# A change to a kernel

A Trainium2 kernel in Tile. Each change is traced through the code before it is run; then its result is given, and at the end why.

## The inputs

From the reference program:

~~~python
D_MODEL = 1024
BATCH = 1
SEQ = 256
DEPTH = 2
N_MIXERS = 2
N_ATTN_LAYERS = (DEPTH + 1) // 2
N_SSM_LAYERS = DEPTH // 2
HEAD_DIM = 64
N_HEADS = D_MODEL // (2 * HEAD_DIM)
Q_BLOCK = 128
REL_BUCKETS = 32
REL_MAX_DIST = 128
GROUP_CH = 16
GROUPS = D_MODEL // GROUP_CH
SSM_STATE = 64
SSM_CHUNK = 128
D_FF = 2816
FFN_RESIDUAL = 0.5
PLE_DIM = 256
N_NORMS = 8
RMS_EPS = 1e-6
NEG_INF = -1e30
kernel_name = "hybrid_diffattn_s5_macaron_trunk"
~~~

The reference program's inputs, by name, type and shape:

~~~text
x: float32 [1, 256, 1024]
p: float32 [2, 1, 256, 256]
norm_g: float32 [2, 8, 1024]
ffn_w_in: float32 [2, 2, 1024, 5632]
ffn_w_out: float32 [2, 2, 2816, 1024]
attn_w_qkv: float32 [1, 1024, 3072]
attn_w_o: float32 [1, 1024, 1024]
attn_lam: float32 [1, 4, 64]
attn_subln_g: float32 [1, 128]
rel_bias: float32 [32, 16]
ssm_lam_re: float32 [1, 64, 64]
ssm_lam_im: float32 [1, 64, 64]
ssm_log_dt: float32 [1, 64]
ssm_b_re: float32 [1, 64, 64, 16]
ssm_b_im: float32 [1, 64, 64, 16]
ssm_c_re: float32 [1, 64, 16, 64]
ssm_c_im: float32 [1, 64, 16, 64]
ssm_d: float32 [1, 1024]
ssm_w_glu: float32 [1, 1024, 2048]
ssm_b_glu: float32 [1, 2048]
ple_w_proj: float32 [2, 256, 1024]
ple_w_gate: float32 [2, 1024, 1024]
~~~

## The kernel

This version passes the check below. Parts that the changes do not touch are left out, as marked.

~~~python
import math
from contextlib import ExitStack, nullcontext
import concourse.bass as bass
import concourse.tile as tile
from concourse import mybir
from concourse.masks import make_identity
from concourse._compat import with_exitstack
F32 = mybir.dt.float32
F32R = mybir.dt.float32r
BF16 = mybir.dt.bfloat16
AF = mybir.ActivationFunctionType
ALU = mybir.AluOpType
AX = mybir.AxisListType
P = 128
D = 1024
KT = D // P
FF = 2816
FT = FF // P
NB = 9
OPT = {'a2h': 0,
 'at': {'attn': [3, 1], 'f00': [3, 2], 'f01': [6, 2], 'f11': [3, 2], 'glu': [3, 2], 'ple0': [4, 2]},
 'banks': {'000': 1, '001': 0, '020': 2, '021': 1, '140': 1, '141': 1, '160': 2, '161': 1},
# ... lines 23 to 36 left out
 'pt2': [1, 2],
# ... lines 38 to 47 left out
 'wait2': {},
 'xpr': [[1, 2, 3], []]}
LAG = 5
PJ_AT = OPT.get("pj", 6)
QKV_ORDER = [tuple(a) for a in OPT.get("order", [(0, 0), (1, 0), (0, 1), (1, 1), (2, 0), (2, 1)])]
LAG = OPT.get("lag", LAG)
EPS = 1e-6
NEG_INF = -1e30
MAGIC = 1.5 * 2.0 ** 23
TWO_PI = (6.28125, 0.0019350051879882812, 3.019916050561733e-07)
LN2 = (0.693145751953125, 1.4286068203094172e-06)
PRE_OFFSET = [800] * 7 + [0]
ACC = 4
SSM_OFFSET = OPT.get("ssm", 300)
HEAD_OFFSET = 300
STAGES = [("ffn", 0, 0), ("attn",), ("ffn", 0, 1), ("ple", 0),
          ("ffn", 1, 0), ("ssm",), ("ffn", 1, 1), ("ple", 1)]
TABLE_EVERY = OPT.get("every", 3)
LAMBDA_INIT = 0.8 - 0.6 * math.exp(0.0)
def bucket_ranges(n_buckets=32, max_dist=128, n=256):
    exact = n_buckets // 2
    of = []
    for d in range(n):
        if d < exact:
            of.append(d)
        else:
            large = exact + int(math.log(d / exact) / math.log(max_dist / exact) * (n_buckets - exact))
            of.append(min(large, n_buckets - 1))
    return [(of.index(b), n - of[::-1].index(b)) for b in range(n_buckets)]
class Weights:
    def __init__(self, nc, raw_pool, split_pool, specs):
        self.nc, self.raw_pool, self.split_pool = nc, raw_pool, split_pool
        self.specs, self.tiles, self.next = specs, {}, 0
        self.order = nullcontext
        self.limit = len(specs)
        self.hold = (nullcontext, nullcontext)
        self.on_pool = set()
        self.pending = []
        self.split_limit = len(specs)
        self.raws = 3
    def advance(self, upto, force=-1):
        nc = self.nc
        self.flush(force)
        while self.next < min(upto, len(self.specs), self.limit) and len(self.pending) < self.raws:
# ... lines 92 to 94 left out
            if shape is None:
                pair = [self.split_pool.tile([P, 1024], F32, tag=tag, name=f"{tag}{n}") for tag in ("hi", "lo")]
# ... lines 97 to 101 left out
            raw = self.raw_pool.tile([P, 1024], F32, tag="raw", name=f"raw{n}")
# ... lines 103 to 109 left out
    def flush(self, force):
        nc = self.nc
        while self.pending and self.pending[0][0] < max(self.split_limit, force + 1):
            n, raw = self.pending.pop(0)
            hi = self.split_pool.tile([P, 1024], F32R, tag="hi", name=f"hi{n}")
            lo = self.split_pool.tile([P, 1024], F32R, tag="lo", name=f"lo{n}")
            with self.hold[0]():
                nc.scalar.copy(hi, raw)
            with self.hold[1]():
                (nc.gpsimd if n in self.on_pool else nc.vector).tensor_tensor(lo, raw, hi.bitcast(F32), ALU.subtract)
            self.tiles[n] = (hi, lo)
NAMES = ["x", "p", "norm_g", "ffn_w_in", "ffn_w_out", "attn_w_qkv", "attn_w_o", "attn_lam", "attn_subln_g", "rel_bias",
# ... lines 122 to 124 left out
def trunk(ctx, tc, x, p, norm_g, ffn_w_in, ffn_w_out, attn_w_qkv, attn_w_o, attn_lam, attn_subln_g,
# ... lines 126 to 129 left out
    const = ctx.enter_context(tc.tile_pool(name="const", bufs=1))
    raw_pool = ctx.enter_context(tc.tile_pool(name="raw", bufs=3))
    split_pool = ctx.enter_context(tc.tile_pool(name="split", bufs=NB))
    act_pool = ctx.enter_context(tc.tile_pool(name="act", bufs=1))
    big_pool = ctx.enter_context(tc.tile_pool(name="big", bufs=1))
    work = ctx.enter_context(tc.tile_pool(name="work", bufs=2))
    small = ctx.enter_context(tc.tile_pool(name="small", bufs=4))
    dram = ctx.enter_context(tc.tile_pool(name="dram", bufs=1, space=bass.MemoryType.DRAM))
    ps_acc = ctx.enter_context(tc.tile_pool(name="ps_acc", bufs=ACC, space=bass.MemoryType.PSUM))
    ps_tr = ctx.enter_context(tc.tile_pool(name="ps_tr", bufs=2, space=bass.MemoryType.PSUM))
    ps_extra = {}
    def extra_banks(name):
        if "cm" in ps_extra:
            ps_extra["cm"].__exit__(None, None, None)
        ps_extra["cm"] = tc.tile_pool(name=name, bufs=1, space=bass.MemoryType.PSUM)
        ps_extra["pool"] = ps_extra["cm"].__enter__()
    def bank(tag, name):
        return ps_extra["pool"].tile([P, 512], F32, tag=tag, name=name)
    extra_banks("ps_attn")
    attn_pool_cm = tc.tile_pool(name="attn", bufs=2)
    ident = const.tile([P, P], F32, name="ident")
    make_identity(nc, ident)
    neg_half = const.tile([P, 8], F32, name="neg_half")
    nc.gpsimd.memset(neg_half, -0.5)
    xs = []
    for b in range(2):
        xb = const.tile([P, D], F32, name=f"x{b}")
# ... lines 157 to 159 left out
    g_nat = work.tile([P, P], F32, tag="gnat", name="g_nat", bufs=1)
    nc.scalar.dma_start(g_nat, norm_g.rearrange("i n (k c) -> (i n k) c", c=P))
    g_ps = ps_tr.tile([P, 512], F32, tag="tr", name="g_ps")
    nc.tensor.transpose(g_ps[:, :P], g_nat, ident)
    gT = const.tile([P, P], F32, name="gT")
    nc.vector.tensor_copy(gT, g_ps[:, :P])
    def gcol(i, n, k):
        j = (i * 8 + n) * KT + k
        return gT[:, j:j + 1]
    specs = []
    def unit(src, *shape):
        specs.append((src, shape))
        return len(specs) - 1
    def pair(a, b):
        specs.append(((a, b), None))
        return len(specs) - 1
# ... lines 176 to 188 left out
    def ple_units(i):
        return [unit(ple_w_gate[i, k * P:(k + 1) * P, :], 1024) for k in range(KT)]
    pp_d = dram.tile([2, 2, P, 512], F32, name="pp_d")
    def proj_units(i):
        return [unit(ple_w_proj[i, k * P:(k + 1) * P, :], 1024) for k in range(2)]
    def attn_units():
        qkv = []
        for n, (part, grp) in enumerate(QKV_ORDER):
            if n == PJ_AT:
                pj = proj_units(0)
            col = part * D + grp * 512
            qkv.append([unit(attn_w_qkv[0, kp * 256:(kp + 1) * 256, col:col + 512].rearrange(
                "(k p) n -> p k n", p=P), 2, 512) for kp in range(4)])
        if PJ_AT > 5:
            pj = proj_units(0)
        return qkv, pj, [unit(attn_w_o[0, k * P:(k + 1) * P, :], 1024) for k in range(KT)]
    if any(st[0] == "ssm" for st in stages):
        v_d = dram.tile([8, P, 1024], F32, name="v_d")
        o_d = dram.tile([8, P, 2, 512], F32, name="o_d")
        m_d = dram.tile([16, 64, 15, 16], F32, name="m_d")
        u_d = dram.tile([2, 2, P, 512], F32, name="u_d")
        t_d = dram.tile([P, 8, 1024], F32, name="t_d")
    def ssm_units():
        pj = proj_units(1)
        vs = [pair(v_d[2 * pr], v_d[2 * pr + 1]) for pr in range(2, 4)]
        tos = [pair(t_d[:, gp], o_d[gp].rearrange("p e x -> p (e x)")) for gp in range(8)]
        glu = []
        for c in range(2):
            for part in (1, 0):
                col = part * D + c * 512
                glu.append([unit(ssm_w_glu[0, kp * 256:(kp + 1) * 256, col:col + 512].rearrange(
                    "(k p) n -> p k n", p=P), 2, 512) for kp in range(4)])
        return pj, vs, tos, glu
# ... lines 222 to 231 left out
    W = Weights(nc, raw_pool, split_pool, specs)
# ... lines 233 to 236 left out
    def flat(u):
        return [u] if isinstance(u, int) else [a for e in u for a in flat(e)]
# ... lines 239 to 243 left out
    def take(b, n):
        W.advance(min(used[1] + NB, n + NB), n)
        used[b] = n + 1 if b == 1 else used[b]
        if b == 1:
            used[1] = n
        return W.tiles[n]
    marks = {}
    def after_transposes(b, key, left):
        at, step = OPT["at"].get(key, (0, 1))
        n = (at - left) // step + 1 if at else 0
        if b == 0 or n <= 0 or not marks.get(0):
            return nullcontext()
        return tc.issue_after(marks[0][min(2 * n, KT) - 1])
    def mm3(out_ap, st_hi, st_lo, w_hi, w_lo, start, stop):
        nc.tensor.matmul(out_ap, st_hi, w_hi, start=start, stop=False)
        nc.tensor.matmul(out_ap, st_hi, w_lo, start=False, stop=False)
        nc.tensor.matmul(out_ap, st_lo, w_hi, start=False, stop=stop)
    def urgent(key, which):
        return tc.high_priority(offset=100) if key in OPT[which] else nullcontext()
    def rsqrt_of(parts, eps, name):
        v = small.tile([P, 1], F32, tag="rs_v", name=f"v_{name}")
        if len(parts) == 2:
            nc.gpsimd.tensor_scalar(v, parts[0], parts[1], eps, ALU.add, ALU.add)
        else:
            nc.gpsimd.tensor_scalar(v, parts[0], eps, None, ALU.add)
        r = small.tile([P, 1], F32, tag="rs_r", name=f"r_{name}")
        nc.gpsimd.tensor_tensor(r, v, neg_half[:, 0:1], ALU.pow)
        return r
    def split_T(psum, hi, lo, scale):
        return (nc.scalar.activation(hi, psum, AF.Copy, scale=scale).ins,
                nc.vector.scalar_tensor_tensor(lo, psum, scale, hi.bitcast(F32), ALU.mult, ALU.subtract).ins)
    def split_plain(psum, hi, lo):
        nc.scalar.copy(hi, psum)
        nc.vector.tensor_tensor(lo, psum, hi.bitcast(F32), ALU.subtract)
    def pre_norm(b, i, n):
        xb = xs[b]
        hi = act_pool.tile([P, KT, P], F32R, tag=f"xT_hi{b}", name=f"xThi{i}{n}{b}")
        lo = act_pool.tile([P, KT, P], F32R, tag=f"xT_lo{b}", name=f"xTlo{i}{n}{b}")
        extra = OPT["banks"].get(f"{i}{n}{b}", 0)
        pts = [bank(f"a{j}", f"xT_ps{i}{n}{b}{j + 2}") for j in range(2)] if extra else []
        if extra < 2:
            pts = [ps_tr.tile([P, 512], F32, tag="tr", name=f"xT_ps{i}{n}{b}{j}") for j in range(2)] + pts
# ... lines 286 to 298 left out
        junk = work.tile([P, D], BF16, tag="sg", name=f"junk{i}{n}{b}")
        ss = small.tile([P, 1], F32, tag="ss", name=f"ss{i}{n}{b}")
# ... lines 301 to 304 left out
    def load_gain(i, n):
        t = work.tile([P, D], F32, tag="gain", name=f"gain{i}{n}", bufs=1)
        with W.order():
            nc.sync.dma_start(t, norm_g[i, n:n + 1, :].broadcast_to([P, D]))
        return t
    def post_norm(b, halves, gain, factor, name):
        xb = xs[b]
        parts = []
        junk = act_pool.tile([P, D], BF16, tag=f"xT_hi{b}", name=f"junk{name}")
        yg = act_pool.tile([P, D], F32, tag=f"xT_lo{b}", name=f"yg{name}")
        for j, h in enumerate(halves):
            s = small.tile([P, 1], F32, tag="ssp", name=f"ss{name}{j}")
# ... lines 317 to 331 left out
    def gain_for(i, n):
        if (i, n) not in gains:
            gains[(i, n)] = load_gain(i, n)
        return gains[(i, n)]
    def two_halves(b, accs, hi, lo, units, key):
        tail = OPT["tail"].get(key, 1)
        for k in range(len(units)):
# ... lines 339 to 349 left out
    def ffn(b, i, f, up, down):
        n = 0 if f == 0 else 4
        nm = f"{i}{f}{b}"
        with urgent(f"f{i}{f}", "first"):
            hi, lo, r = pre_norm(b, i, n)
        hT_hi = big_pool.tile([P, FT, P], F32R, tag=f"hT_hi{b}", name=f"hThi{nm}")
        hT_lo = big_pool.tile([P, FT, P], F32R, tag=f"hT_lo{b}", name=f"hTlo{nm}")
        for c in range(6):
            if c < 5:
                accs = []
                for part in range(2):
                    acc = ps_acc.tile([P, 512], F32, tag="acc", name=f"up{nm}{c}{part}")
# ... lines 362 to 372 left out
            else:
                acc = ps_acc.tile([P, 512], F32, tag="acc", name=f"up{nm}{c}")
# ... lines 375 to 383 left out
            sg = work.tile([P, 512], F32, tag="sg", name=f"sg{nm}{c}")
            nc.scalar.activation(sg[:, :w], gp, AF.Silu, scale=r)
            h = work.tile([P, 512], F32, tag="h", name=f"h{nm}{c}")
            nc.vector.scalar_tensor_tensor(h[:, :w], up_, r, sg[:, :w], ALU.mult, ALU.mult)
            pt = ps_tr.tile([P, 512], F32, tag="tr", name=f"hT_ps{nm}{c}")
# ... lines 389 to 394 left out
        accs = [ps_acc.tile([P, 512], F32, tag="acc", name=f"dn{nm}{j}") for j in range(2)]
# ... lines 396 to 398 left out
    def proj(b, i, proj_units):
        nm = f"proj{i}{b}"
        p_nat = work.tile([P, 256], F32, tag="h", name=f"pn{nm}")
        nc.scalar.dma_start(p_nat, p[i, 0, b * P:(b + 1) * P, :])
        pT_hi = act_pool.tile([P, 2, P], F32R, tag="pT_hi", name=f"pThi{nm}", bufs=1)
        pT_lo = act_pool.tile([P, 2, P], F32R, tag="pT_lo", name=f"pTlo{nm}", bufs=1)
        pt = ps_tr.tile([P, 512], F32, tag="tr", name=f"pT_ps{nm}")
# ... lines 406 to 408 left out
        pp = [ps_acc.tile([P, 512], F32, tag="acc", name=f"pp{nm}{j}") for j in range(2)]
# ... lines 410 to 415 left out
        for j in range(2):
            t = (ssm["pool"].tile([P, 512], F32, tag=f"pp{b}{j}", name=f"ppo{nm}{j}") if i else
                 work.tile([P, 512], F32, tag="h", name=f"ppo{nm}{j}"))
# ... lines 419 to 424 left out
    def ple(b, i, gate_units):
        nm = f"ple{i}{b}"
# ... lines 427 to 429 left out
        gt = [ps_acc.tile([P, 512], F32, tag="acc", name=f"gt{nm}{j}") for j in range(2)]
# ... lines 431 to 441 left out
        for j in range(2):
            sg = work.tile([P, 512], F32, tag="sg", name=f"sig{nm}{j}")
            nc.scalar.activation(sg, gt[j], AF.Sigmoid, scale=r)
            m = work.tile([P, 512], F32, tag="h", name=f"m{nm}{j}")
# ... lines 446 to 451 left out
    if any(st[0] == "attn" for st in stages):
# ... lines 453 to 455 left out
        qz = [attn_pool.tile([P, 4, 2, P], F32, tag=f"qz{b}", name=f"qz{b}", bufs=1) for b in range(2)]
# ... lines 457 to 459 left out
        rb_nat = work.tile([P, P], F32, tag="gnat", name="rb_nat", bufs=1)
# ... lines 461 to 464 left out
        rbT = const.tile([16, 32], F32, name="rbT")
        nc.vector.tensor_copy(rbT, rb_ps[0:16, 0:32])
        tab = work.tile([16, 384], F32, tag="sg", name="tab")
# ... lines 468 to 470 left out
        tab_d = dram.tile([16, 384], F32, name="tab_d")
        nc.gpsimd.dma_start(tab_d, tab)
        lam_b = work.tile([P, 4, 64], F32, tag="h", name="lam_b")
        nc.sync.dma_start(lam_b, attn_lam.rearrange("o a d -> o (a d)").broadcast_to([P, 256]).rearrange(
            "p (a d) -> p a d", a=4))
        lam_pr = work.tile([P, 2, 64], F32, tag="sg", name="lam_pr")
        for j in range(2):
            nc.vector.tensor_tensor(lam_pr[:, j], lam_b[:, 2 * j], lam_b[:, 2 * j + 1], ALU.mult)
        lam_s = const.tile([P, 2], F32, name="lam_s")
        nc.vector.tensor_reduce(lam_s, lam_pr, AX.X, ALU.add)
        lam_e = const.tile([P, 2], F32, name="lam_e")
        nc.scalar.activation(lam_e, lam_s, AF.Exp)
        neg_lam = const.tile([P, 1], F32, name="neg_lam")
        nc.vector.scalar_tensor_tensor(neg_lam, lam_e[:, 1:2], -LAMBDA_INIT, lam_e[:, 0:1], ALU.add, ALU.subtract)
        sub_g = const.tile([P, 1], F32, name="sub_g")
# ... lines 486 to 489 left out
    def attn_shared():
        if not shared:
            flat = [big_pool.tile([P, FT * P], F32, tag=f"hT_{nm}", name=f"attn_{nm}") for nm in ("hi0", "lo0")]
            shared["kT"] = flat[0][:, :2048].rearrange("p (h k) -> p h k", h=8)
            shared["v"] = flat[1][:, :2048].rearrange("p (t c) -> p t c", t=2)
            shared["oT"] = []
            for nm in ("hi1", "lo1"):
                t = big_pool.tile([P, 2, KT, P], F32R, tag=f"hT_{nm}", name=f"oT_{nm}")
                shared["oT"].append((t[:, 0], t[:, 1]))
            more = attn_pool.tile([P, 6, 256], F32, tag="at", name="at", bufs=1)
            shared["at"] = [t[:, 2048 + 256 * j:2304 + 256 * j] for t in flat for j in range(3)] + [more[:, j] for j in range(6)]
        return shared["kT"], shared["v"], shared["oT"]
    def weights_of(b, h):
        return shared["at"][h] if b else shared["at"][8 + h // 2][:, (h % 2) * P:(h % 2) * P + P]
    def scores(b, h):
        kT = shared["kT"]
        nk = P * (b + 1)
        nm = f"{h}_{b}"
        bias = attn_pool.tile([P, 2, 256], F32, tag="bias", name=f"bias{nm}", bufs=3)
# ... lines 509 to 515 left out
        s = attn_pool.tile([P, 2, 256], F32, tag="s", name=f"s{nm}", bufs=3)
        sv = s[:, :, 0:nk]
        nc.vector.tensor_tensor(sv, spv, bias[:, :, 0:nk], ALU.add)
        mx = small.tile([P, 2], F32, tag="mx", name=f"mx{nm}")
        nc.vector.tensor_reduce(mx, sv, AX.X, ALU.max, negate=True)
        z = small.tile([P, 2], F32, tag="z", name=f"z{nm}")
        for m in range(2):
            nc.scalar.activation(s[:, m, 0:nk], s[:, m, 0:nk], AF.Exp, bias=mx[:, m:m + 1], accum_out=z[:, m:m + 1])
        rz = small.tile([P, 2], F32, tag="rz", name=f"rz{nm}")
        nc.vector.reciprocal(rz, z)
        c1 = small.tile([P, 1], F32, tag="c1", name=f"c1{nm}")
        nc.vector.tensor_tensor(c1, rz[:, 1:2], neg_lam, ALU.mult)
        at = weights_of(b, h)
        nc.vector.tensor_scalar(at, s[:, 0, 0:nk], rz[:, 0:1], None, ALU.mult)
        nc.vector.scalar_tensor_tensor(at, s[:, 1, 0:nk], c1, at, ALU.mult, ALU.add)
    def attend(b, h, on):
        nk = P * (b + 1)
        nm = f"{h}_{b}"
        at = weights_of(b, h)
# ... lines 535 to 537 left out
        aT = attn_pool.tile([P, 256], F32, tag="aT", name=f"aT{nm}")
# ... lines 539 to 543 left out
    def attention(b, qkv_units, pj_units, o_units):
        nm = f"at{b}"
# ... lines 546 to 548 left out
        r8 = small.tile([P, 1], F32, tag="r8", name=f"r8{nm}")
# ... lines 550 to 552 left out
        def normed(grp, on):
            ss = small.tile([P, 4], F32, tag="ss4", name=f"ss{nm}{grp}")
            junk = work.tile([P, D], BF16, tag="sg", name=f"junk{nm}{grp}")
# ... lines 556 to 558 left out
            v4 = small.tile([P, 4], F32, tag="v4", name=f"v4{nm}{grp}")
            nc.gpsimd.tensor_scalar(v4, ss, 1.0 / P, EPS, ALU.mult, ALU.add)
            r4 = small.tile([P, 4], F32, tag="r4", name=f"r4{nm}{grp}")
            nc.gpsimd.tensor_tensor(r4, v4, neg_half[:, 0:4], ALU.pow)
            nc.vector.tensor_tensor(on, on, r4.broadcast_to([P, 4, P]), ALU.mult)
            pt = ps_tr.tile([P, 512], F32, tag="tr", name=f"oT_ps{nm}{grp}")
# ... lines 565 to 568 left out
        def attend_group(grp):
            ons[grp] = on = attn_pool.tile([P, 4, P], F32, tag=f"on{b}", name=f"on{nm}{grp}", bufs=2)
            with tc.high_priority(offset=HEAD_OFFSET):
                for h in range(grp * 4, grp * 4 + 4):
                    attend(b, h, on)
        ons = {}
        for n, (part, grp) in enumerate(QKV_ORDER):
            if n == PJ_AT:
                yield from proj(b, 0, pj_units)
            acc = ps_acc.tile([P, 512], F32, tag="acc", name=f"qkv{nm}{grp}{part}")
# ... lines 579 to 590 left out
            nat = work.tile([P, 512], F32, tag="sg", name=f"nat{nm}{grp}{part}")
            nc.scalar.activation(nat, acc, AF.Copy, scale=r8 if part == 0 else r)
            pt = ps_tr.tile([P, 512], F32, tag="tr", name=f"qkT{nm}{grp}{part}")
# ... lines 594 to 613 left out
        accs = [ps_acc.tile([P, 512], F32, tag="acc", name=f"wo{nm}{j}") for j in range(2)]
# ... lines 615 to 617 left out
    ssm = {}
    def cmul(eng, pool, out_r, out_i, ar, ai, br, bi, shape, nm, neg_i=False):
        n = math.prod(shape)
        def tmps(k):
            both = pool.tile([P, 512], F32, tag="pt", name=f"cm{nm}{k}", bufs=1)
            ts_ = [both[:, 256 * j:256 * j + n] for j in range(2)]
            return ts_ if len(shape) == 1 else [t.rearrange("p (a b) -> p a b", a=shape[0]) for t in ts_]
        t = tmps(0)
        eng.tensor_tensor(t[0], ar, br, ALU.mult)
        eng.tensor_tensor(t[1], ai, bi, ALU.mult)
        eng.tensor_tensor(out_r, t[0], t[1], ALU.subtract)
        t = tmps(2)
        eng.tensor_tensor(t[0], ar, bi, ALU.mult)
        eng.tensor_tensor(t[1], ai, br, ALU.mult)
        if neg_i:
            eng.scalar_tensor_tensor(out_i, t[0], -1.0, t[1], ALU.mult, ALU.subtract)
        else:
            eng.tensor_tensor(out_i, t[0], t[1], ALU.add)
    def exact_exp(out_, in_, n, nm):
        y, r, e = (small.tile([P, 32], F32, tag=f"ex{j}", name=f"ex{nm}{j}", bufs=1)[:, :n] for j in range(3))
        v = nc.vector
        two = small.tile([P, 32], F32, tag="ex3", name=f"ex{nm}3", bufs=1)[:, :n]
# ... lines 640 to 649 left out
    def ssm_exp():
        nat = work.tile([P, P], F32, tag="gnat", name="ssm_nat", bufs=1)
        dtt = const.tile([P, 2], F32, name="ssm_dt")
# ... lines 653 to 657 left out
        dt_ = const.tile([P, 2], F32, name="ssm_dt_exp")
# ... lines 659 to 664 left out
        lam = const.tile([P, 4, 32], F32, name="ssm_lam")
        nc.vector.tensor_copy(lam.rearrange("p a c -> p (a c)"), pt[:, :P])
        rho = const.tile([P, 32], F32, name="ssm_rho")
        exact_exp(rho, lam[:, 2, :], 32, "rho")
        ssm["lam"], ssm["rho"] = lam, rho
    def ssm_tables(pool, keep):
# ... lines 671 to 673 left out
        def tmp(nm):
            return pool.tile([P, 32], F32, tag=f"s_{nm}", name=f"st_{nm}", bufs=1)
# ... lines 676 to 684 left out
        sc = [(-1.0) ** j / math.factorial(2 * j + 1) for j in range(8)]
        cc = [(-1.0) ** j / math.factorial(2 * j) for j in range(9)]
        for acc, co in ((ps, sc), (pc, cc)):
# ... lines 688 to 692 left out
        ar, ai = (pool.tile([P, 9, 32], F32, tag=t, name=t, bufs=1) for t in ("ar", "ai"))
# ... lines 694 to 715 left out
        er = keep.tile([P, 8, 4, 32], F32, tag="er", name="er", bufs=1)
        ei = keep.tile([P, 8, 4, 32], F32, tag="ei", name="ei", bufs=1)
        rh = keep.tile([P, 8, 4, 32], F32, tag="rh", name="rh", bufs=1)
# ... lines 719 to 725 left out
        ssm["er"], ssm["ei"], ssm["rh"] = er, ei, rh
# ... lines 727 to 738 left out
        nr, den, t1, t2 = tmp("n"), tmp("y"), tmp("z2"), tmp("ps")
# ... lines 740 to 755 left out
        for nm, src in (("re", ssm_b_re), ("im", ssm_b_im)):
            t = pool.tile([P, 32, 16], F32, tag="v" + nm[0], name=f"braw{nm}", bufs=1)
            nc.sync.dma_start(t, src[0].rearrange("(c e) p h -> (e p) c h", e=2))
            bb.append(t)
        br = pool.tile([P, 32, 16], F32, tag="br", name="br", bufs=1)
        bi = pool.tile([P, 32, 16], F32, tag="bi", name="bi", bufs=1)
        gb = pool.tile([P, 32, 16], F32, tag="cn", name="gb", bufs=1)
# ... lines 763 to 772 left out
        cs = []
        for nm, src in (("re", ssm_c_re), ("im", ssm_c_im)):
            ct = pool.tile([P, 4, 8, 16], F32, tag=f"c{nm}", name=f"c{nm}", bufs=1)
            csrc = src[0].rearrange("(a g) h p -> (g h) a p", g=8)
            for hf in range(2):
                cn = pool.tile([P, 4, 2, 64], F32, tag="cn", name=f"cn{nm}{hf}", bufs=1)
# ... lines 779 to 784 left out
                for e in range(2):
                    v.tensor_copy(ct[64 * e:64 * e + 64, 2 * hf:2 * hf + 2], pv[64 * e:64 * e + 64, :, :, e, :])
            cs.append(ct)
            yield
        c_re, c_im = cs
        msb = pool.tile([P, 8, 2, 4, 16], F32, tag="msb", name="msb", bufs=1)
        cps = []
        for j in range(2):
            cp = pool.tile([P, 4, 2, 16], F32, tag=f"cp{j}", name=f"cp{j}", bufs=1)
# ... lines 794 to 798 left out
        def products(out_r, out_i, ar_, ai_, br_, bi_, nm):
            g = nc.gpsimd
            t = pool.tile([P, 512], F32, tag="pt", name=f"pt{nm}", bufs=1).rearrange("p (q k h) -> p q k h", q=4, k=8)
            g.tensor_tensor(out_r, ar_, br_, ALU.mult)
            g.tensor_tensor(t, ai_, bi_, ALU.mult)
            g.tensor_tensor(out_r, out_r, t, ALU.subtract)
            g.tensor_tensor(out_i, ai_, br_, ALU.mult)
            g.tensor_tensor(t, ar_, bi_, ALU.mult)
            g.tensor_tensor(out_i, out_i, t, ALU.add)
        zt = pool.tile([16, 112], F32, tag="vr", name="zt", bufs=1)
# ... lines 809 to 811 left out
        for gp in range(8):
            vr = pool.tile(shp, F32, tag="vr", name=f"vr{gp}", bufs=1)
            vi = pool.tile(shp, F32, tag="vi", name=f"vi{gp}", bufs=1)
            A = [t[:, :, gp, 0:8].broadcast_to(shp) for t in a4]
            B = [t[:, :, gp:gp + 1, :].broadcast_to(shp) for t in b4]
            products(vr, vi, *A, *B, f"v{gp}")
            for e in range(2):
                sl = slice(64 * e, 64 * e + 64)
                nc.gpsimd.tensor_copy(cps[0][sl, :, e, :], c_re[sl, :, gp, :])
                nc.gpsimd.tensor_scalar(cps[1][sl, :, e, :], c_im[sl, :, gp, :], -1.0, None, ALU.mult)
            for i in range(2):
                vt = pool.tile([P, 2, 4, 64], F32, tag="cn", name=f"vt{gp}{i}", bufs=1)
# ... lines 824 to 836 left out
            mt = work.tile([P, P], F32, tag="gnat", name=f"mt{gp}", bufs=1)
# ... lines 838 to 842 left out
            o_r = pool.tile(shp, F32, tag="vr", name=f"or{gp}", bufs=1)
            o_i = pool.tile(shp, F32, tag="vi", name=f"oi{gp}", bufs=1)
            A = [t[:, :, gp, 1:9].broadcast_to(shp) for t in a4]
            C = [t[:, :, gp:gp + 1, :].broadcast_to(shp) for t in cs]
            products(o_r, o_i, *A, *C, f"o{gp}")
            for e in range(2):
                for ri, t in enumerate((o_r, o_i)):
                    nc.sync.dma_start(o_d[gp, ri * 64:ri * 64 + 64, e, :],
                                        t[64 * e:64 * e + 64].rearrange("p q t h -> p (q t h)"))
            yield
        m16 = msb.rearrange("p g e q h -> p (g e q) h")
        for q in range(4):
            db = pool.tile([16, 16, 16], F32, tag="cn", name=f"db{q}", bufs=1)
            nc.gpsimd.dma_start(db, ssm_d[:, 256 * q:256 * q + 256].rearrange("o (g h) -> o g h", h=16).broadcast_to([16, 16, 16]))
            dg = pool.tile([16, 16, 16], F32, tag="vi", name=f"dg{q}", bufs=1)
# ... lines 858 to 870 left out
    def ssm_u(b):
        if "A" not in ssm:
            gr = big_pool.tile([P, 640], F32, tag="hT_lo0", name="ssm_sel")
# ... lines 874 to 876 left out
            nc.vector.tensor_reduce(ssm["one"], ident.rearrange("p (j s) -> p s j", s=8), AX.X, ALU.add)
# ... lines 878 to 882 left out
            ssm["A"] = big_pool.tile([P, 8, 256], F32, tag="hT_hi0", name="ssmA")
# ... lines 884 to 895 left out
        junk = act_pool.tile([P, D], BF16, tag=f"xT_hi{b}", name=f"junku{b}")
        ss = small.tile([P, 1], F32, tag="ss", name=f"ssu{b}")
# ... lines 898 to 900 left out
    def take2(n):
        W.advance(min(used[1] + NB, n + NB), n)
        used[0] = used[1] = n
        return W.tiles[n]
    def ssm_core(pool, vs, tos):
        A = ssm["A"]
        if OPT["sl"] is not None:
            W.split_limit = min(plan[("ssm",)][3][0])
        ush_xf = big_pool.tile([P, 2560], F32, tag="hT_hi1", name="ush")
        ush = ush_xf[:, :2048].rearrange("p (g t) -> p g t", t=P)
        A2 = big_pool.tile([P, 16, 8, 16], F32, tag="hT_lo1", name="ssmA2")
# ... lines 912 to 924 left out
        for g4 in range(4):
            pt = ps_tr.tile([P, 512], F32, tag="tr", name=f"u_ps{g4}")
            for j in range(4):
                G = 4 * g4 + j
# ... lines 929 to 931 left out
        S_xf = big_pool.tile([P, 2560], F32, tag="hT_lo0", name="ssmS")
        S = S_xf[:, :2048].rearrange("p (g r e n) -> p g r e n", g=8, r=2, e=2)
        xfs = [[t[:, 2048 + 256 * e:2304 + 256 * e].rearrange("p (c j) -> p c j", j=32) for e in range(2)]
               for t in (S_xf, ush_xf)]
        yg = big_pool.tile([P, 2, 8, 8, 16], F32, tag="hT_hi0", name="ssmY")
        X = []
        zeros = pool.tile([1, 512], BF16, tag="zeros", name="zeros", bufs=1)
        nc.gpsimd.memset(zeros, 0.0)
        def grouped(out_ap, st_, w, **flags):
            for q in range(4):
                nc.tensor.matmul(out_ap[32 * q:32 * q + 32], st_[:, 32 * q:32 * q + 32], w[:, q * P:(q + 1) * P],
                                 skip_group_check=True, **flags)
        def products(pr):
            acc = ps_acc.tile([P, 512], F32, tag="acc", name=f"y_ps{pr}")
            nc.tensor.matmul(acc, zeros[:, :P], zeros, start=True, stop=False, skip_group_check=True)
            for gg in range(2):
                tt, to = take2(tos[2 * pr + gg])
                for e in range(2):
                    j = 2 * gg + e
                    grouped(acc[:, j * P:(j + 1) * P], ush[:, 4 * pr + j, :], tt[:, e * 512:e * 512 + 512],
                            start=False, stop=False)
            return acc
        def outputs(pr, acc):
            for gg in range(2):
                tt, to = W.tiles[tos[2 * pr + gg]]
                for e in range(2):
                    j = 2 * gg + e
                    grouped(acc[:, j * P:(j + 1) * P], X[pr][e][:, gg * P:(gg + 1) * P], to[:, e * 512:e * 512 + 512],
                            start=False, stop=True)
            nc.scalar.activation(yg[:, pr // 2, :, 4 * (pr % 2):4 * (pr % 2) + 4, :].rearrange("p t g h -> p g t h"),
                                 acc.rearrange("p (g t h) -> p g t h", g=4, t=8), AF.Gelu_apprx_tanh)
        for pr in range(4):
# ... lines 964 to 972 left out
            st = ps_tr.tile([P, 512], F32, tag="tr", name=f"st_ps{pr}")
# ... lines 974 to 978 left out
            er, ei, rh = (ssm[k][:, 2 * pr:2 * pr + 2].rearrange("p g q j -> p (g q j)") for k in ("er", "ei", "rh"))
            er2 = er.rearrange("p (o x) -> p o x", o=1).broadcast_to([P, 2, 256])
            if pr % 2:
                r4 = big_pool.tile([P, 5, 2, 256], F32, tag="hT_lo1", name=f"rt{pr}")
                r4 = [r4[:, j] for j in range(5)]
            else:
                r4 = [act_pool.tile([P, 2, 2, 256], F32, tag=f"xT_{x}{pr // 2}", name=f"rt{x}{pr}") for x in ("hi", "lo")]
                r4 = [t[:, j] for t in r4 for j in range(2)]
            def rt(nm):
                if nm == "s" and pr % 2 == 0:
                    return work.tile([P, 2, 256], F32, tag="sg", name=f"rts{pr}")
                return r4["abcds".index(nm)]
            v = nc.vector
            t1, t2, w, y = rt("a"), rt("b"), rt("c"), rt("d")
            v.tensor_tensor(t1, stv, er2, ALU.mult)
            if pr in OPT["pt2"]:
                sc = rt("s")
                nc.scalar.copy(sc, stv)
                nc.gpsimd.tensor_tensor(t2[:, 0], sc[:, 1], ei, ALU.mult)
                nc.gpsimd.tensor_tensor(t2[:, 1], sc[:, 0], ei, ALU.mult)
                v.tensor_tensor(w[:, 0], t1[:, 0], t2[:, 0], ALU.add)
                v.tensor_tensor(w[:, 1], t1[:, 1], t2[:, 1], ALU.subtract)
            else:
                v.tensor_tensor(t2[:, 0], stv[:, 1], ei, ALU.mult)
                v.scalar_tensor_tensor(t2[:, 1], stv[:, 0], -1.0, ei, ALU.mult, ALU.mult)
                v.tensor_tensor(w, t1, t2, ALU.add)
            for ri in range(2):
                v.tensor_tensor_scan(y[:, ri], rh, w[:, ri], 0.0, ALU.mult, ALU.add)
            t1, t2 = rt("a"), rt("b")
            v.tensor_tensor(t1, y, er2, ALU.mult)
            nc.gpsimd.tensor_tensor(t2[:, 0], y[:, 1], ei, ALU.mult)
            nc.gpsimd.tensor_tensor(t2[:, 1], y[:, 0], ei, ALU.mult)
            t1v, t2v = (t.rearrange("p r (c j) -> p r c j", j=32) for t in (t1, t2))
            xe = []
            for e in range(2):
                xf = xfs[pr % 2][e]
                nc.gpsimd.memset(xf[:, :, 0:1], 0.0)
                sl = slice(64 * e, 64 * e + 64)
                (nc.gpsimd if pr in OPT["xpr"][e] else v).tensor_tensor(xf[0:64, :, 1:32], t1v[sl, 0, :, 0:31], t2v[sl, 0, :, 0:31], ALU.subtract)
                xl = v.scalar_tensor_tensor(xf[64:128, :, 1:32], t1v[sl, 1, :, 0:31], -1.0, t2v[sl, 1, :, 0:31],
                                       ALU.mult, ALU.subtract)
                xe.append(xf.rearrange("p c j -> p (c j)"))
            X.append(xe)
# ... lines 1022 to 1025 left out
            if pr:
                outputs(pr - 1, acc_y)
            acc_y = products(pr)
            if pr == OPT["sl"]:
                W.hold = nullcontext, nullcontext
        outputs(3, acc_y)
        yT = [(act_pool.tile([P, KT, P], F32R, tag=f"xT_hi{b}", name=f"yThi{b}"),
               act_pool.tile([P, KT, P], F32R, tag=f"xT_lo{b}", name=f"yTlo{b}")) for b in range(2)]
        for hf in range(2):
            for tt in range(2):
                pt = ps_tr.tile([P, 512], F32, tag="tr", name=f"y_tr{hf}{tt}")
# ... lines 1037 to 1044 left out
    def glu_bias(c):
        if ("bt", c) not in ssm:
            ssm["bt", c] = bt = ssm["pool"].tile([P, 2, 512], F32, tag="bglu", name=f"bglu{c}", bufs=2)
            for part in range(2):
                with W.order():
                    nc.sync.dma_start(bt[:, part], ssm_b_glu[:, part * D + c * 512:part * D + (c + 1) * 512].broadcast_to([P, 512]))
        return ssm["bt", c]
    def ssm_glu(b, glu):
        nm = f"glu{b}"
        gain = gain_for(1, 3) if not OPT["g3"] else None
        hi, lo = ssm["yT"][b]
        ms = []
        for c in range(2):
# ... lines 1058 to 1060 left out
            accs = [ps_acc.tile([P, 512], F32, tag="acc", name=f"z{nm}{c}{part}") for part in range(2)]
            for part, acc in enumerate(accs):
                units = glu[2 * c + part]
                def half(kp, kk):
                    k = kp * 2 + kk
                    sl = slice(kk * 512, (kk + 1) * 512)
                    wh, wl = W.tiles[units[kp]]
                    with after_transposes(b, "glu", KT - k + (0 if part and c else 100)):
                        mm3(acc, hi[:, k, :], lo[:, k, :], wh[:, sl], wl[:, sl], k == 0, k == KT - 1)
# ... lines 1070 to 1078 left out
            z2 = work.tile([P, 512], F32, tag="sg", name=f"z2{nm}{c}")
            m = work.tile([P, 512], F32, tag="h", name=f"m{nm}{c}")
# ... lines 1081 to 1090 left out
        if b == 0:
            for _ in range(OPT["wait2"].get("glu", 0)):
                yield
    has_ssm = any(st[0] == "ssm" for st in stages)
# ... lines 1095 to 1098 left out
    def start_tables():
        if any(st[0] == "attn" for st in stages):
            attn_pool_cm.__exit__(None, None, None)
        extra_banks("ps_tables")
        if has_ssm:
            pre["keep_cm"] = tc.tile_pool(name="ssm_keep", bufs=1)
            pre["tab_cm"] = tc.tile_pool(name="ssm_tab", bufs=1)
            keep = ctx.enter_context(pre["keep_cm"])
            tab_pool = pre["tab_cm"].__enter__()
            gen = ssm_tables(tab_pool, keep)
            pre["gen"] = gen
    def tables_step():
        if pre["gen"] is not None:
            try:
                with tc.high_priority(offset=-PRE_OFFSET[min(pre["n"], len(PRE_OFFSET) - 1)]):
                    pre["every"] = next(pre["gen"]) or TABLE_EVERY
                pre["n"] += 1
            except StopIteration:
                pre["gen"] = None
                pre["tab_cm"].__exit__(None, None, None)
                ssm["pool"] = pool = ctx.enter_context(tc.tile_pool(name="ssm_work", bufs=1))
    def load_v():
        for pr in range(2):
            ssm["V", pr] = [ssm["pool"].tile([P, 1024], F32, tag=("bglu", "vx")[pr], name=f"V{pr}{j}", bufs=2)
                            for j in range(2)]
            for j in range(2):
                nc.sync.dma_start(ssm["V", pr][j], v_d[2 * pr + j])
    def end_tables():
        while pre["gen"] is not None:
            tables_step()
        extra_banks("ps_ssm")
# ... lines 1130 to 1189 left out
_OUT_SHAPE = (1, 256, 1024)
def kernel(**inputs):
# ... lines 1192 to 1194 left out
    nc = _bacc.Bacc("TRN2", target_bir_lowering=False, num_devices=1)
    arrays, args = {}, []
    for name in NAMES:
        a = _np.ascontiguousarray(inputs[name])
        arrays[f"in_{name}_dram"] = a
        args.append(nc.dram_tensor(f"in_{name}_dram", a.shape, mybir.dt.from_np(a.dtype), kind="ExternalInput").ap())
    out = nc.dram_tensor("out_0_dram", _OUT_SHAPE, F32, kind="ExternalOutput").ap()
# ... lines 1202 to 1206 left out
~~~

## The check

Each version is built for the chip and then run in the instruction-level simulator with its race detector on. The run must end, and the outputs must be finite and agree with the reference within bounds. A version can fail by a data race, a semaphore race, a deadlock, NaN or inf, wrong values, a read of memory that it has not written, or a refusal by the build. The simulator fills memory that was never written with NaN and refuses most reads of bytes that still belong to an earlier tile. Tile gives a tile its slot at its first write; tiles of one tag take their slots in the order in which the code first writes them, while other ready work may be reordered; a deadlock over slots is found when the kernel is built.

## Change 1, to the kernel above

~~~diff
--- before.py
+++ after.py
@@ -34,7 +34,7 @@
  'pj': 6,
  'pool': {},
  'post': {'pnat0': 1, 'pnglu0': 2},
- 'pt2': [1, 2],
+ 'pt2': [],
  'qz': 0,
  'sl': 1,
  'slh': 1,
@@ -45,8 +45,7 @@
  'vl': 8,
  'vpre': 2,
  'wait': 3,
- 'wait2': {},
- 'xpr': [[1, 2, 3], []]}
+ 'wait2': {}}
 LAG = 5
 PJ_AT = OPT.get("pj", 6)
 QKV_ORDER = [tuple(a) for a in OPT.get("order", [(0, 0), (1, 0), (0, 1), (1, 1), (2, 0), (2, 1)])]
@@ -714,7 +713,8 @@
             cmul(v, pool, vr_, vi_, ur, ui, ur, ui, [32], f"sq{m}")
             ur, ui = vr_, vi_
         er = keep.tile([P, 8, 4, 32], F32, tag="er", name="er", bufs=1)
-        ei = keep.tile([P, 8, 4, 32], F32, tag="ei", name="ei", bufs=1)
+        eis = keep.tile([P, 2, 8, 4, 32], F32, tag="ei", name="eis", bufs=1)
+        ei = eis[:, 1]
         rh = keep.tile([P, 8, 4, 32], F32, tag="rh", name="rh", bufs=1)
         nc.gpsimd.memset(er[:, :, :, 0:1], 1.0)
         nc.gpsimd.memset(ei[:, :, :, 0:1], 0.0)
@@ -723,7 +723,7 @@
         v.tensor_copy(er[:, :, :, 1], ur.rearrange(perm, q=4))
         v.tensor_copy(ei[:, :, :, 1], ui.rearrange(perm, q=4))
         nc.gpsimd.tensor_copy(rh[:, :, :, 1:32], r8.rearrange(perm, q=4).broadcast_to([P, 8, 4, 31]))
-        ssm["er"], ssm["ei"], ssm["rh"] = er, ei, rh
+        ssm["er"], ssm["eis"], ssm["rh"] = er, eis, rh
         yield
         erf, eif = (t.rearrange("p g q j -> p (g q) j") for t in (er, ei))
         for m in (1, 2, 4, 8, 16):
@@ -736,6 +736,8 @@
                      b_r, b_i, [16, w], f"e{m}{h}")
             if m >= 4:
                 yield
+        nc.gpsimd.tensor_scalar(eis[:, 0].rearrange("p g q j -> p (g q j)"), ei.rearrange("p g q j -> p (g q j)"), -1.0, None,
+                                ALU.mult)
         nr, den, t1, t2 = tmp("n"), tmp("y"), tmp("z2"), tmp("ps")
         v.tensor_scalar(nr, ar[:, 1, :], -1.0, None, ALU.add)
         v.tensor_tensor(t1, lam[:, 0, :], lam[:, 0, :], ALU.mult)
@@ -783,10 +785,14 @@
                     nc.tensor.transpose(pt[:, a * P:(a + 1) * P], cn[:, a].rearrange("p d n -> p (d n)"), ident)
                 pv = pt.rearrange("p (q g e h) -> p q g e h", q=2, g=8, e=2)
                 for e in range(2):
-                    v.tensor_copy(ct[64 * e:64 * e + 64, 2 * hf:2 * hf + 2], pv[64 * e:64 * e + 64, :, :, e, :])
+                    dst, src_ = ct[64 * e:64 * e + 64, 2 * hf:2 * hf + 2], pv[64 * e:64 * e + 64, :, :, e, :]
+                    if nm == "re":
+                        v.tensor_copy(dst, src_)
+                    else:
+                        v.tensor_scalar(dst, src_, -1.0, None, ALU.mult)
             cs.append(ct)
             yield
-        c_re, c_im = cs
+        c_re, c_in = cs
         msb = pool.tile([P, 8, 2, 4, 16], F32, tag="msb", name="msb", bufs=1)
         cps = []
         for j in range(2):
@@ -796,15 +802,15 @@
         b4 = [t.rearrange("p (q g) h -> p q g h", q=4) for t in (br, bi)]
         a4 = [t.rearrange("p k (q g) -> p q g k", q=4) for t in (ar, ai)]
         shp = [P, 4, 8, 16]
-        def products(out_r, out_i, ar_, ai_, br_, bi_, nm):
+        def products(out_r, out_i, ar_, ai_, br_, bi_, nm, conj=False):
             g = nc.gpsimd
             t = pool.tile([P, 512], F32, tag="pt", name=f"pt{nm}", bufs=1).rearrange("p (q k h) -> p q k h", q=4, k=8)
             g.tensor_tensor(out_r, ar_, br_, ALU.mult)
             g.tensor_tensor(t, ai_, bi_, ALU.mult)
-            g.tensor_tensor(out_r, out_r, t, ALU.subtract)
-            g.tensor_tensor(out_i, ai_, br_, ALU.mult)
-            g.tensor_tensor(t, ar_, bi_, ALU.mult)
-            g.tensor_tensor(out_i, out_i, t, ALU.add)
+            g.tensor_tensor(out_r, out_r, t, ALU.add if conj else ALU.subtract)
+            g.tensor_tensor(out_i, ar_, bi_, ALU.mult)
+            g.tensor_tensor(t, ai_, br_, ALU.mult)
+            g.tensor_tensor(out_i, out_i, t, ALU.subtract if conj else ALU.add)
         zt = pool.tile([16, 112], F32, tag="vr", name="zt", bufs=1)
         nc.gpsimd.memset(zt, 0.0)
         nc.gpsimd.dma_start(m_d[:, :, 0:7, :].rearrange("i g k o -> i g (k o)"),
@@ -818,7 +824,7 @@
             for e in range(2):
                 sl = slice(64 * e, 64 * e + 64)
                 nc.gpsimd.tensor_copy(cps[0][sl, :, e, :], c_re[sl, :, gp, :])
-                nc.gpsimd.tensor_scalar(cps[1][sl, :, e, :], c_im[sl, :, gp, :], -1.0, None, ALU.mult)
+                nc.gpsimd.tensor_copy(cps[1][sl, :, e, :], c_in[sl, :, gp, :])
             for i in range(2):
                 vt = pool.tile([P, 2, 4, 64], F32, tag="cn", name=f"vt{gp}{i}", bufs=1)
                 pt = bank("a0", f"v_ps{gp}{i}")
@@ -844,11 +850,9 @@
             o_i = pool.tile(shp, F32, tag="vi", name=f"oi{gp}", bufs=1)
             A = [t[:, :, gp, 1:9].broadcast_to(shp) for t in a4]
             C = [t[:, :, gp:gp + 1, :].broadcast_to(shp) for t in cs]
-            products(o_r, o_i, *A, *C, f"o{gp}")
-            for e in range(2):
-                for ri, t in enumerate((o_r, o_i)):
-                    nc.sync.dma_start(o_d[gp, ri * 64:ri * 64 + 64, e, :],
-                                        t[64 * e:64 * e + 64].rearrange("p q t h -> p (q t h)"))
+            products(o_r, o_i, *A, *C, f"o{gp}", conj=True)
+            for ri, t in enumerate((o_r, o_i)):
+                nc.sync.dma_start(o_d[gp, :, ri, :], t.rearrange("p q t h -> p (q t h)"))
             yield
         m16 = msb.rearrange("p g e q h -> p (g e q) h")
         for q in range(4):
@@ -931,8 +935,7 @@
                 ush[:, 4 * g4:4 * g4 + 4, :].rearrange("p a t -> p (a t)"), pt)
         S_xf = big_pool.tile([P, 2560], F32, tag="hT_lo0", name="ssmS")
         S = S_xf[:, :2048].rearrange("p (g r e n) -> p g r e n", g=8, r=2, e=2)
-        xfs = [[t[:, 2048 + 256 * e:2304 + 256 * e].rearrange("p (c j) -> p c j", j=32) for e in range(2)]
-               for t in (S_xf, ush_xf)]
+        xfs = [t[:, 2048:2560].rearrange("p (r c j) -> p r c j", r=2, j=32) for t in (S_xf, ush_xf)]
         yg = big_pool.tile([P, 2, 8, 8, 16], F32, tag="hT_hi0", name="ssmY")
         X = []
         zeros = pool.tile([1, 512], BF16, tag="zeros", name="zeros", bufs=1)
@@ -954,10 +957,11 @@
         def outputs(pr, acc):
             for gg in range(2):
                 tt, to = W.tiles[tos[2 * pr + gg]]
-                for e in range(2):
-                    j = 2 * gg + e
-                    grouped(acc[:, j * P:(j + 1) * P], X[pr][e][:, gg * P:(gg + 1) * P], to[:, e * 512:e * 512 + 512],
-                            start=False, stop=True)
+                for r in range(2):
+                    for e in range(2):
+                        j, sl = 2 * gg + e, slice(64 * e, 64 * e + 64)
+                        grouped(acc[:, j * P:(j + 1) * P], X[pr][sl, r, gg * P:(gg + 1) * P], to[sl, r * 512:r * 512 + 512],
+                                start=False, stop=r == 1)
             nc.scalar.activation(yg[:, pr // 2, :, 4 * (pr % 2):4 * (pr % 2) + 4, :].rearrange("p t g h -> p g t h"),
                                  acc.rearrange("p (g t h) -> p g t h", g=4, t=8), AF.Gelu_apprx_tanh)
         for pr in range(4):
@@ -976,49 +980,29 @@
                 for gg in range(2):
                     nc.tensor.transpose(stv[:, ri, gg * P:(gg + 1) * P],
                                         S[:, 2 * pr + gg, ri].rearrange("p e n -> p (e n)"), ident)
-            er, ei, rh = (ssm[k][:, 2 * pr:2 * pr + 2].rearrange("p g q j -> p (g q j)") for k in ("er", "ei", "rh"))
+            er, rh = (ssm[k][:, 2 * pr:2 * pr + 2].rearrange("p g q j -> p (g q j)") for k in ("er", "rh"))
             er2 = er.rearrange("p (o x) -> p o x", o=1).broadcast_to([P, 2, 256])
-            if pr % 2:
-                r4 = big_pool.tile([P, 5, 2, 256], F32, tag="hT_lo1", name=f"rt{pr}")
-                r4 = [r4[:, j] for j in range(5)]
+            eis = ssm["eis"][:, :, 2 * pr:2 * pr + 2].rearrange("p r g q j -> p r (g q j)")
+            if pr == 1:
+                r4 = big_pool.tile([P, 4, 2, 256], F32, tag="hT_lo1", name=f"rt{pr}")
+                t1, t2, w, y = (r4[:, j] for j in range(4))
             else:
-                r4 = [act_pool.tile([P, 2, 2, 256], F32, tag=f"xT_{x}{pr // 2}", name=f"rt{x}{pr}") for x in ("hi", "lo")]
-                r4 = [t[:, j] for t in r4 for j in range(2)]
-            def rt(nm):
-                if nm == "s" and pr % 2 == 0:
-                    return work.tile([P, 2, 256], F32, tag="sg", name=f"rts{pr}")
-                return r4["abcds".index(nm)]
+                r4 = [act_pool.tile([P, 2, 2, 256], F32, tag=f"xT_{x}{pr // 2 % 2 if pr < 3 else 0}", name=f"rt{x}{pr}")
+                      for x in ("hi", "lo")]
+                t1, t2, w, y = (t[:, j] for t in r4 for j in range(2))
             v = nc.vector
-            t1, t2, w, y = rt("a"), rt("b"), rt("c"), rt("d")
             v.tensor_tensor(t1, stv, er2, ALU.mult)
-            if pr in OPT["pt2"]:
-                sc = rt("s")
-                nc.scalar.copy(sc, stv)
-                nc.gpsimd.tensor_tensor(t2[:, 0], sc[:, 1], ei, ALU.mult)
-                nc.gpsimd.tensor_tensor(t2[:, 1], sc[:, 0], ei, ALU.mult)
-                v.tensor_tensor(w[:, 0], t1[:, 0], t2[:, 0], ALU.add)
-                v.tensor_tensor(w[:, 1], t1[:, 1], t2[:, 1], ALU.subtract)
-            else:
-                v.tensor_tensor(t2[:, 0], stv[:, 1], ei, ALU.mult)
-                v.scalar_tensor_tensor(t2[:, 1], stv[:, 0], -1.0, ei, ALU.mult, ALU.mult)
-                v.tensor_tensor(w, t1, t2, ALU.add)
+            v.tensor_tensor(t2, stv[:, ::-1], eis, ALU.mult)
+            v.tensor_tensor(w, t1, t2, ALU.subtract)
             for ri in range(2):
                 v.tensor_tensor_scan(y[:, ri], rh, w[:, ri], 0.0, ALU.mult, ALU.add)
-            t1, t2 = rt("a"), rt("b")
             v.tensor_tensor(t1, y, er2, ALU.mult)
-            nc.gpsimd.tensor_tensor(t2[:, 0], y[:, 1], ei, ALU.mult)
-            nc.gpsimd.tensor_tensor(t2[:, 1], y[:, 0], ei, ALU.mult)
+            (nc.gpsimd if pr in OPT["pt2"] else v).tensor_tensor(t2, y[:, ::-1], eis, ALU.mult)
+            xf = xfs[pr % 2]
+            nc.gpsimd.memset(xf[:, :, :, 0:1], 0.0)
             t1v, t2v = (t.rearrange("p r (c j) -> p r c j", j=32) for t in (t1, t2))
-            xe = []
-            for e in range(2):
-                xf = xfs[pr % 2][e]
-                nc.gpsimd.memset(xf[:, :, 0:1], 0.0)
-                sl = slice(64 * e, 64 * e + 64)
-                (nc.gpsimd if pr in OPT["xpr"][e] else v).tensor_tensor(xf[0:64, :, 1:32], t1v[sl, 0, :, 0:31], t2v[sl, 0, :, 0:31], ALU.subtract)
-                xl = v.scalar_tensor_tensor(xf[64:128, :, 1:32], t1v[sl, 1, :, 0:31], -1.0, t2v[sl, 1, :, 0:31],
-                                       ALU.mult, ALU.subtract)
-                xe.append(xf.rearrange("p c j -> p (c j)"))
-            X.append(xe)
+            xl = v.tensor_tensor(xf[:, :, :, 1:32], t1v[:, :, :, 0:31], t2v[:, :, :, 0:31], ALU.add)
+            X.append(xf.rearrange("p r c j -> p r (c j)"))
             if pr == OPT["sl"]:
                 W.split_limit = len(specs)
                 if OPT["slh"]:
@@ -1192,7 +1176,7 @@
     import numpy as _np
     import concourse.bacc as _bacc
     from concourse.bass_utils import run_bass_kernel_spmd as _run
-    nc = _bacc.Bacc("TRN2", target_bir_lowering=False, num_devices=1)
+    nc = _bacc.Bacc("TRN2", target_bir_lowering=False, num_devices=1, dynamic_dma_scratch_size=8192)
     arrays, args = {}, []
     for name in NAMES:
         a = _np.ascontiguousarray(inputs[name])
~~~

### Trace

1. The hunks in order.
- OPT: `pt2` becomes empty and `xpr` is removed.
- `ssm_tables`: `ei` becomes slot 1 of `eis` [P,2,8,4,32] in `keep`, tag "ei". A GpSimd op writes `eis[:,0] = -ei`.
- `ct` for "im" is written negated from PSUM by VectorE and is renamed `c_in`.
- `products` gains `conj`. `cps[1]` becomes a plain copy of `c_in`.
- `o_d[gp]` changes layout from [(ri,n), e, 512] to [(e,n), ri, 512], with two DMAs of 128 partitions.
- `xfs` becomes [P, r=2, c=8, j=32].
- `outputs`: K=128 matmuls become K=64 matmuls at partitions 0 or 64, looped over r and e, into one `acc` bank.
- Scan body: new tags for `r4`, operands `stv[:, ::-1]` and `y[:, ::-1]`, one add into `xf`.
- `Bacc(..., dynamic_dma_scratch_size=8192)`.

2. Do the table signs hold? `c_in = -c_im`.
- `cps[1]` was `-c_im` and is now a copy of `c_in`, the same value.
- With `conj=True`, `out_r = ar*cr + ai*c_in = ar*cr - ai*ci`, which is Re(aC) as before.
- `out_i = ar*c_in - ai*cr = -(ar*ci + ai*cr)`, which is -Im(aC). The sign is flipped against the old table.
- With `conj=False`, `out_i = ar*bi + ai*br`, the old sum with its terms swapped.
- `v.tensor_scalar(dst, src_, -1.0, ...)` has one PSUM input and an SBUF fp32 output, which is legal on VectorE.

3. Is the flip compensated in the scan body? Here `eis[:,0] = -ei` and `eis[:,1] = ei`.
- First rotation: `t2[:,0] = s1*(-ei)` and `t2[:,1] = s0*ei`. Then `w = t1 - t2` gives `w0 = s0*er + s1*ei` and `w1 = s1*er - s0*ei`. The old code had `t2[:,0] = s1*ei`, `t2[:,1] = -s0*ei` and `w = t1 + t2`, so the values match.
- Second rotation: `xf[r=0] = y0*er - y1*ei = Re x` and `xf[r=1] = y1*er + y0*ei = +Im x`.
- The old code stored -Im x in partitions 64:128 against +Im(aC). The new code pairs +Im x with -Im(aC), so the product is unchanged.

4. Who writes `eis[:,0]` before its read? The GpSimd op follows the doubling loop `for m in (1, 2, 4, 8, 16)`, which is meant to fill `ei` up to j=31. It reads all 1024 elements of slot 1 and writes slot 0, a disjoint range of the same partitions. Tile tracks the dependence on the writes of `ei`. `ssm["eis"]` is read only in `ssm_core`, later. The view `"p r g q j -> p r (g q j)"` over two g values is 256 contiguous elements with an r step of 1024, which stays inside the row.

5. Is the reversed view legal? `stv[:, ::-1]` starts at element 256 and steps -256 on a later dim, covering 256..511 and then 0..255 of the same bank. It is the single PSUM tensor input, as the Trainium skill's PSUM page requires of a VectorE instruction. `y[:, ::-1]` and `eis` both start at partition 0, so no quadrant mismatch arises.

6. The tags of `r4`.
- pr=0 takes `xT_hi0`/`xT_lo0`, pr=1 takes `hT_lo1`, pr=2 takes index `2//2%2 = 1`, and pr=3 takes index 0 again.
- The tile of pr=3 waits for the release of the pr=0 tiles. Their last reader is the `xl` add of pr=0, which depends on nothing later.
- `yT[0]` then waits for the `xl` of pr=3. That add precedes `outputs(3)`, which produces `yg`, the input of `yT`. No cycle forms.
- `t1` and `t2` are rewritten after the scan inside the same tile, and Tile orders that write-after-read.

7. Reuse of `xfs`. pr=2 rewrites `xfs[0]`, which `outputs(0)` read during trip pr=1, earlier in code. pr=3 rewrites `xfs[1]` after `outputs(1)` in trip 2. The memset covers j=0 for both r, and `xl` covers j=1..31, so all 512 elements at 2048..2559 are written.

8. Indices in `outputs`.
- `X[pr][sl, r, gg*128:(gg+1)*128]` is [64,128], with partitions (e,n).
- `to[sl, r*512:r*512+512]` is `o_d[gp]` rearranged to [P, (ri x)], with partitions (e,n), which matches the new DMA.
- Both operands start at partition 64e. For each j the sum runs over r=0,1 and 64 states, the same 128 terms as before.
- All matmuls use `start=False` after the zero matmul with `start=True` over the whole bank, so the written-bits are set everywhere and every write adds.

9. Which PE tiles write the bank, and when? `acc` is [P,512] fp32, exactly one bank.
- Run gg=0, r=0. With e=0, four matmuls at row tile 0 (K=64, partitions 0..63) write quadrants q=0..3, columns 0..127.
- With e=1, four matmuls at row tile 64 follow at once and write quadrants 0..3, columns 128..255 of the same bank.
- r=1 repeats this: e=0 at row 0, then e=1 at row 64. gg=1 does the same on columns 256..511.
- So row tile (0, col 32q) and row tile (64, col 32q) both write quadrant q of one bank, only four instructions apart, each with N=128 fp32 columns.

10. Does anything order these writes?
- The Trainium skill's page "TensorE: Matmul & The Clock Gate" states that matmuls start and end in program order. It also states that matmuls in different row groups run concurrently, starting a few ns apart. Order of start and end therefore does not keep their writes from overlapping.
- The Trainium skill's page "PSUM — Partial Sum Buffer" states that different row tiles may not access one bank at the same time and that software must synchronise them. It reports error 1004 at four or more fp32 columns.
- Tile gives two TensorE instructions queue order only, so it adds no semaphore between them. The e=0 and e=1 outputs also occupy disjoint columns.
- The diff adds no wait and no separate PSUM tile per e.
- The old code used K=128, a single row tile, so only column tiles shared the bank. The conflict is new. It first occurs at `outputs(0, acc_y)` in trip pr=1, at the fifth matmul.

11. Space. `eis` grows `keep` by 8*4*32*4 = 4096 bytes per partition. The scratch argument, if it halves the 16 KiB carveout, frees 8192 bytes. The `r4` tile on `hT_lo1` shrinks from 10240 to 8192 bytes. The full total cannot be formed from the printed lines. A smaller descriptor ring could trouble the GpSimd DMAs, such as the broadcasts into `db` and `m_d`. How the builder treats this size the Trainium skill does not say.

12. Weighing. The arithmetic, the indices, the first writes and the tag order all close. The uncertain items are the scratch size and the negative step, and either would show as a refusal at build time. Those are only possible. The fault that follows from the printed lines on every schedule is in `outputs`: row tiles 0 and 64 write the same bank and quadrant back to back with no wait. The forecast is a PSUM bank conflict reported by the race detector. A refusal of the same pattern by the build is the next most likely outcome.

Verdict before the run: it fails with a data race (chance of passing: 22 in 100).

### Result

The version failed with a data race.

~~~text
PsumBankConflict: PSUM bank conflict (core 0): PE WRITE(y_ps0_7161) and the earlier PE WRITE(y_ps0_7161) both use PSUM bank 2, partitions 0-31, and nothing orders them: the earlier instruction is PE instruction #3542 and engine PE is only synchronized with PE instructions through #3521. PSUM collision: two Tensor Engine matmuls from different row tiles (stationary operands at SBUF partitions 0 and 64, tiling mode 64x32) write the same PSUM bank quadrant (partitions 0-31 and 0-31) without ordering. The PE array runs different row tiles of one tiling mode concurrently; on trn2 this is NRT error 1004 (PSUM_COLLISION) at 4 or more fp32 columns per matmul and silently wrong sums at 1-2 columns.
Prior Instruction I-7228 :  PE Matmult wait:S[Pool_49]>=245 out=[dt.float32@y_ps0_7161_set:[[512, 32], [1, 128]]] in=[dt.float32@lo244_7021_set:[[1024, 64], [1, 128]], dt.float32@ssmS_7121_set+2048:[[2560, 64], [1, 32]]] start_tensor_calc=False stop_tensor_calc=False tile_size=(64, 32) tile_position=(0, 0) 
Current Instruction I-7232 :  PE Matmult out=[dt.float32@y_ps0_7161_set+128:[[512, 32], [1, 128]]] in=[dt.float32@lo244_7021_set+65536:[[1024, 64], [1, 128]], dt.float32@ssmS_7121_set+165888:[[2560, 64], [1, 32]]] start_tensor_calc=False stop_tensor_calc=False tile_size=(64, 32) tile_position=(64, 0) 
~~~

## Trying a fix

Steps 9 and 10 found this fault. I-7228 is `outputs(0)` at e=0, tile position (0, 0); I-7232 is e=1, position (64, 0), both on `y_ps0`, bank 2, partitions 0-31. A repair must give each e its own PSUM tile.

~~~diff
--- before.py
+++ after.py
@@ -946,11 +946,12 @@
                                  skip_group_check=True, **flags)
         def products(pr):
-            acc = ps_acc.tile([P, 512], F32, tag="acc", name=f"y_ps{pr}")
-            nc.tensor.matmul(acc, zeros[:, :P], zeros, start=True, stop=False, skip_group_check=True)
+            acc = [ps_acc.tile([P, 512], F32, tag="acc", name=f"y_ps{pr}{e}") for e in range(2)]
+            for e in range(2):
+                nc.tensor.matmul(acc[e], zeros[:, :P], zeros, start=True, stop=False, skip_group_check=True)
             for gg in range(2):
                 tt, to = take2(tos[2 * pr + gg])
                 for e in range(2):
                     j = 2 * gg + e
-                    grouped(acc[:, j * P:(j + 1) * P], ush[:, 4 * pr + j, :], tt[:, e * 512:e * 512 + 512],
+                    grouped(acc[e][:, gg * P:(gg + 1) * P], ush[:, 4 * pr + j, :], tt[:, e * 512:e * 512 + 512],
                             start=False, stop=False)
             return acc
@@ -960,9 +961,10 @@
                 for r in range(2):
                     for e in range(2):
-                        j, sl = 2 * gg + e, slice(64 * e, 64 * e + 64)
-                        grouped(acc[:, j * P:(j + 1) * P], X[pr][sl, r, gg * P:(gg + 1) * P], to[sl, r * 512:r * 512 + 512],
+                        sl = slice(64 * e, 64 * e + 64)
+                        grouped(acc[e][:, gg * P:(gg + 1) * P], X[pr][sl, r, gg * P:(gg + 1) * P], to[sl, r * 512:r * 512 + 512],
                                 start=False, stop=r == 1)
-            nc.scalar.activation(yg[:, pr // 2, :, 4 * (pr % 2):4 * (pr % 2) + 4, :].rearrange("p t g h -> p g t h"),
-                                 acc.rearrange("p (g t h) -> p g t h", g=4, t=8), AF.Gelu_apprx_tanh)
+            for e in range(2):
+                nc.scalar.activation(yg[:, pr // 2, :, 4 * (pr % 2) + e:4 * (pr % 2) + 4:2, :].rearrange("p t g h -> p g t h"),
+                                     acc[e][:, :2 * P].rearrange("p (g t h) -> p g t h", g=2, t=8), AF.Gelu_apprx_tanh)
         for pr in range(4):
             vv = ssm["V", pr] if pr < 2 else take2(vs[pr - 2])
~~~

Each bank now receives K=64 writes from one row tile only, and its reuse waits for the activation that reads it. In code order two `acc` slots are live, or four when adjacent trips overlap, which `ACC` allows. The stepped slice of `yg` puts e at groups e and e+2. The remaining risks are the K=128 writes before K=64 ones in one bank, which are another tiling mode, and a later fault that the race hid. Chance of passing: 77 in 100.

The patched version passed the check.

The run confirms that a tile per `e` closes the reported conflict, and that the K=128 writes before the K=64 ones are accepted; the patched version was not run on a chip. The patch cures the fault and keeps the K=64 matmuls of `outputs`. It gives up one shared bank and one activation per trip: each trip holds two half-used `acc` slots. The hunks were not tested singly. The try's "must" was too strong: a wait between the two row tiles would also have ordered their writes. Its count of `acc` slots rests on left-out lines of the `pr` loop; the pass shows only that no deadlock arose.

## Why change 1 failed

The rule, in the message and on the PSUM page that step 10 names, is that different row tiles of one tiling mode run concurrently and may not write one bank quadrant unsynchronised. Before the change both `e` shared a bank too, but their operands spanned 128 partitions, a single row tile, where queue order suffices. A run on a chip would meet it too: message and page both give error 1004 (not run).

The trace in hindsight. Step 6 was inexact: `xl` is the last reader only of the `xT_hi0` tile that holds `t1` and `t2`, while the `xT_lo0` tile that holds `w` and `y` is last read by the multiply of `y[:, ::-1]` into `t2`; its conclusion stands. Step 3 gave the old first rotation only for `pr` 0 and 3; for the trips in the old `pt2`, 1 and 2, the old code formed `s0*ei` and subtracted it, with the same values of `w`. Steps 9 and 10 decided the case and hold. The doubts of steps 11 and 12 are settled for the build and the simulator: the failing version was built, and the patched version passes with the scratch size, `stv[:, ::-1]` and the signs of steps 2 and 3 kept. Step 4 rested on left-out lines of the doubling loop, and step 11 guessed at the meaning of the scratch argument. Step 12 said without support that trouble from the scratch size would show as a refusal at build time.

To carry over. When matmuls run on slices of the operand partitions, check which PSUM bank and quadrant each row tile writes. Within one bank quadrant, disjoint columns do not separate two row tiles of one tiling mode; put them in different PSUM tiles or order them with a wait.
